# A change to a kernel

A Trainium2 kernel in Tile. Each change is traced through the code before it is run; then its result is given, and at the end why.

## The inputs

From the reference program:

~~~python
D_MODEL = 2048
BATCH = 1
SEQ = 256
DEPTH = 1
MEM_LEN = 256
LRU_WIDTH = D_MODEL // 2
LRU_BLOCKS = 8
LRU_BLOCK_DIM = LRU_WIDTH // LRU_BLOCKS
LRU_CONV_WIDTH = 4
LRU_C = 8.0
NSA_HEADS = 8
NSA_KV_HEADS = 2
NSA_HEAD_DIM = (D_MODEL // 4) // NSA_HEADS
CMP_STRIDE = 16
CMP_BLOCK = 2 * CMP_STRIDE
SLC_BLOCK = 64
N_SELECT = 16
WINDOW = 512
Q_BLOCK = 128
MEM_HEADS = 4
MEM_HEAD_DIM = (D_MODEL // 4) // MEM_HEADS
D_FF = ((8 * D_MODEL // 3) + 255) // 256 * 256
FFN_CONV_WIDTH = 3
LN_EPS = 1e-5
NEG_INF = -1e30
FORCE_SCORE = 1e9
kernel_name = 'hymba_style_lru_nsa_memxattn_convffn_deepnorm'
~~~

The reference program's inputs, by name, type and shape:

~~~text
x: float32 [1, 256, 2048]
mem: float32 [1, 256, 2048]
ln_in_g: float32 [2048]
ln_in_b: float32 [2048]
w_in: float32 [1, 2048, 3864]
lru_conv_w: float32 [1, 4, 1024]
lru_conv_b: float32 [1, 1024]
lru_wa: float32 [1, 8, 128, 128]
lru_ba: float32 [1, 8, 128]
lru_wx: float32 [1, 8, 128, 128]
lru_bx: float32 [1, 8, 128]
lru_lam: float32 [1, 1024]
cmp_pe_k: float32 [1, 32, 64]
cmp_w1_k: float32 [1, 32, 64, 64]
cmp_w2_k: float32 [1, 64, 64]
cmp_pe_v: float32 [1, 32, 64]
cmp_w1_v: float32 [1, 32, 64, 64]
cmp_w2_v: float32 [1, 64, 64]
w_mem_kv: float32 [1, 2048, 1024]
w_out: float32 [1, 2048, 2048]
ln1_g: float32 [1, 2048]
ln1_b: float32 [1, 2048]
ffn_w_up: float32 [1, 2048, 11264]
ffn_conv_w: float32 [1, 3, 11264]
ffn_conv_b: float32 [1, 11264]
ffn_w_down: float32 [1, 5632, 2048]
ln2_g: float32 [1, 2048]
ln2_b: float32 [1, 2048]
~~~

## The kernel

This version passes the check below.

~~~python
import math
from collections import deque
from contextlib import ExitStack
import concourse.bass as bass
import concourse.tile as tile
from concourse import mybir
from concourse._compat import with_exitstack
import concourse._compat as _compat
def _warn_once_fixed(msg, *args, **kwargs):
    kwargs.pop("level", None)
    pass
_compat.warn_once_per_call_stack = _warn_once_fixed
_compat.log.warn_once_per_call_stack = _warn_once_fixed
try:
    import concourse.bass as _b
    _b.log.warn_once_per_call_stack = _warn_once_fixed
except Exception:
    pass
F32 = mybir.dt.float32
F32R = mybir.dt.float32r
BF = mybir.dt.bfloat16
AF = mybir.ActivationFunctionType
OP = mybir.AluOpType
AX = mybir.AxisListType
PSUM = bass.MemoryType.PSUM
D = 2048
S = 256
KT = D // 128
DFF = 5632
FB = DFF // 128
NE = 1024
NVG = 280
ALPHA = math.sqrt(math.sqrt(2.0))
EPS = 1e-5
NSA_SCALE = 64 ** -0.5
MEM_SCALE = 128 ** -0.5
_P = {}
_off = 0
for _n, _w in (("ln1_g", 16), ("ln1_b", 16), ("fcw", 264), ("fcb", 88), ("ident", 128),
               ("lnin_g", 16), ("lnin_b", 16), ("convw", 32), ("convb", 8), ("ba", 8), ("bx", 8),
               ("lam", 8), ("pek", 16), ("pev", 16), ("diag", 256), ("cmask", 120),
               ("cvalid", 2), ("w2k", 128), ("w2v", 128)):
    _P[_n] = slice(_off, _off + _w)
    _off += _w
NP = _off
NP1 = _P["convw"].start
@with_exitstack
def hymba_layer(ctx, tc, x, memT, params, rows, wab, w1, wmem, win, wvg, wout, wup, wdn, out):
    nc = tc.nc
    V, A, G, T = nc.vector, nc.scalar, nc.gpsimd, nc.tensor
    fix = ctx.enter_context(tc.tile_pool(name="fix", bufs=1))
    ws = ctx.enter_context(tc.tile_pool(name="ws", bufs=3))
    sm = ctx.enter_context(tc.tile_pool(name="sm", bufs=4))
    pp = ctx.enter_context(tc.tile_pool(name="pp", bufs=2, space=PSUM))
    mixstack = ExitStack()
    mx = mixstack.enter_context(tc.tile_pool(name="mx", bufs=1))
    ctx.enter_context(tc.manual_schedule())
    prm = fix.tile([128, NP1], F32, name="prm")
    negh = fix.tile([128, 1], F32, name="negh")
    identb = fix.tile([128, 128], BF, name="identb")
    diagb = fix.tile([128, 2, 128], BF, name="diagb")
    cmaskb = fix.tile([128, 2, 4, 2, 15], BF, name="cmaskb")
    st1 = [fix.tile([128, 24], F32, name="st%d" % i) for i in range(2)]
    fix.tile([128, 64], F32, name="gap0")
    hq = [fix.tile([128, 4, S], F32R, name="h%d" % i) for i in range(8)]
    def hH(kt, cols=slice(0, S)):
        return hq[kt // 4][:, kt % 4, cols]
    def hL(kt, cols=slice(0, S)):
        return hq[4 + kt // 4][:, kt % 4, cols]
    res = fix.tile([128, 2, D], F32, name="res")
    fix.tile([128, 16], F32, name="gap1")
    sm.tile([128, 112], F32, name="gap2", bufs=1)
    oH = mx.tile([128, KT, S], F32R, name="oH")
    oL = mx.tile([128, KT, S], F32R, name="oL")
    for n in ("lruR", "lruI", "lruT", "qmem", "kmem", "vmem", "qn", "xc0", "xc1"):
        mx.tile([128, 4, S], F32, name=n)
    prm2 = mx.tile([128, NP - NP1], F32, name="prm2")
    ident = prm[:, _P["ident"]]
    def P(name, i=0, n=1):
        s = _P[name].start + i
        return prm[:, s:s + n] if s < NP1 else prm2[:, s - NP1:s - NP1 + n]
    RAW = 4
    LOOK = 2
    steps = []
    def chunk(src, n, mm, after=None, split=True, parts=1, alt=None, late=False):
        steps.append(dict(src=src, n=n, mm=mm, after=after, split=split, parts=parts, alt=alt, late=late))
    state = {"i": 0, "load": 0, "high": 0, "low": 0}
    raws, splits = {}, {}
    def pieces(j):
        n, p = steps[j]["n"], steps[j]["parts"]
        return [slice(a * n // p, (a + 1) * n // p) for a in range(p)]
    def load_part(j, a):
        if a == 0:
            raws[j] = ws.tile([128, NE], F32, name="raw", bufs=RAW)
        s = pieces(j)[a]
        nc.sync.dma_start(raws[j][:, s], steps[j]["src"][:, s])
    def load(j):
        for a in range(steps[j]["parts"]):
            load_part(j, a)
        if j in extra:
            extra.pop(j)()
    def part_tile(j, k, name, bufs):
        if steps[j]["alt"]:
            pool, names = steps[j]["alt"]
            return pool().tile([128, NE], F32R, name=names[k])
        return ws.tile([128, NE], F32R, name=name, bufs=bufs)
    def high_part(j):
        if not steps[j]["split"]:
            splits[j] = [raws[j], None]
            return
        h = part_tile(j, 0, "wH", 4)
        for s in pieces(j):
            A.activation(h[:, s], raws[j][:, s], AF.Copy)
        splits[j] = [h, None]
    def low_part(j):
        r = raws.pop(j)
        if steps[j]["split"]:
            l = part_tile(j, 1, "wL", 3)
            for s in pieces(j):
                V.tensor_sub(l[:, s], r[:, s], splits[j][0][:, s].bitcast(F32))
            splits[j][1] = l
    def upto(what, j, f):
        while state[what] < min(j + 1, len(steps)):
            f(state[what])
            state[what] += 1
    def advance():
        j = state["i"] + LOOK
        for k in (j, j + 1):
            upto("load", k + RAW - 1, load)
            upto("high", k, high_part)
            upto("low", k - 1, low_part)
    bg = deque()
    live = []
    width = {"n": 1}
    def pump(rounds):
        for _ in range(rounds):
            if len(live) < width["n"] and bg:
                live.append(bg.popleft())
            for g in list(live):
                try:
                    next(g)
                except StopIteration:
                    live.remove(g)
    def drain():
        while bg or live:
            pump(1)
    def run(end, rounds):
        while state["i"] < end:
            i = state["i"]
            if not steps[i]["late"]:
                advance()
            h, l = splits.pop(i)
            steps[i]["mm"](h, l)
            if steps[i]["late"]:
                advance()
            if steps[i]["after"]:
                steps[i]["after"]()
            state["i"] += 1
            pump(rounds)
    def split_act(dh, dl, src):
        A.activation(dh, src, AF.Copy)
        V.tensor_sub(dl, src, dh.bitcast(F32))
    def t_mm(acc, h, l, kts, first, last):
        n = len(kts)
        for a, kt in enumerate(kts):
            w = h[:, a * 128:(a + 1) * 128]
            T.matmul(acc, w, hH(kt), start=(first and a == 0), stop=False, skip_group_check=True)
            T.matmul(acc, w, hL(kt), start=False, stop=False, skip_group_check=True)
        for a, kt in enumerate(kts):
            T.matmul(acc, l[:, a * 128:(a + 1) * 128], hH(kt), start=False,
                     stop=(last and a == n - 1), skip_group_check=True)
    def m_mm(acc, m, h, l, xh, xl, kts, N, first, last):
        n = len(kts)
        ms = slice(m * 128, (m + 1) * 128)
        for a, kt in enumerate(kts):
            w = slice(a * N, (a + 1) * N)
            T.matmul(acc, xh(kt, ms), h[:, w], start=(first and a == 0), stop=False)
            T.matmul(acc, xl(kt, ms), h[:, w], start=False, stop=False)
        for a, kt in enumerate(kts):
            T.matmul(acc, xh(kt, ms), l[:, a * N:(a + 1) * N], start=False, stop=(last and a == n - 1))
    def rstd_of(st, nblk):
        mv = sm.tile([128, 2], F32, name="mv")
        V.bn_aggr(mv, st[:, :nblk * 6])
        rs = sm.tile([128, 2], F32, name="rs")
        V.tensor_scalar(rs[:, 0:1], mv[:, 1:2], EPS, None, op0=OP.add)
        G.tensor_tensor(rs[:, 1:2], rs[:, 0:1], negh, op=OP.pow)
        return mv, rs
    def normalise(dst, src, mv, rs):
        V.tensor_scalar(dst, src, mv[:, 0:1], rs[:, 1:2], op0=OP.subtract, op1=OP.mult)
    mraw = {}
    def aH(kt, cols):
        return oH[:, kt, cols]
    def aL(kt, cols):
        return oL[:, kt, cols]
    def mem_load(q, a=0, n=4):
        if a == 0:
            mraw[q] = mx.tile([128, 4, S], F32, name=("lruR", "lruI")[q % 2])
        nc.sync.dma_start(mraw[q][:, a:a + n, :], memT[:, q * 4 + a:q * 4 + a + n, :])
    def mem_split(q, s):
        ks = slice(q * 4 + s * 2, q * 4 + s * 2 + 2)
        split_act(oH[:, ks, :], oL[:, ks, :], mraw[q][:, s * 2:s * 2 + 2, :])
    def x_load(q):
        m, c = divmod(q, 2)
        nc.sync.dma_start(res[:, m, c * NE:(c + 1) * NE], x[m * 128:(m + 1) * 128, c * NE:(c + 1) * NE])
    extra = {3: lambda: mem_load(1), 4: lambda: x_load(0), 5: lambda: x_load(1), 6: lambda: mem_load(2),
             8: lambda: nc.sync.dma_start(prm, params[:, :NP1]), 9: lambda: x_load(2), 10: lambda: x_load(3),
             11: lambda: mem_load(3), 13: lambda: nc.sync.dma_start(prm2, params[:, NP1:])}
    V.memset(negh, -0.5)
    kmem = mx.tile([128, 4, S], F32, name="kmem")
    vmem = mx.tile([128, 2, 512], F32, name="vmem")
    qms = {}
    macc = {}
    def mem_chunk(p):
        def mk(h, l):
            if p == 0:
                for b in range(2):
                    macc["k", b] = pp.tile([128, 2, S], F32, name="acc", bufs=3)
            if p == 0:
                mem_split(0, 1)
            if p % 2 == 1 and p < 7:
                mem_split(p // 2 + 1, 0)
                mem_split(p // 2 + 1, 1)
            for w, part in ((h, 0), (h, 1), (l, 0)):
                for e in range(2):
                    kt = 2 * p + e
                    for b in range(4):
                        T.matmul(macc["k", b // 2][:, b % 2, :], w[:, e * 512 + b * 128:e * 512 + b * 128 + 128],
                                 (oL if part else oH)[:, kt, :],
                                 start=(kt == 0 and w is h and part == 0 and b % 2 == 0),
                                 stop=(kt == KT - 1 and w is l), skip_group_check=True)
        def mvv(h, l):
            if p == 0:
                macc["v", 0] = pp.tile([128, 512], F32, name="acc", bufs=3)
                macc["v", 1] = pp.tile([128, 512], F32, name="o", bufs=1)
            for m in range(2):
                m_mm(macc["v", m], m, h, l, aH, aL, (2 * p, 2 * p + 1), 512, p == 0, p == 7)
        def done_k():
            A.activation(kmem[:, 0:2, :], macc["k", 0], AF.Copy)
            V.tensor_copy(kmem[:, 2:4, :], macc["k", 1])
        def done_v():
            A.activation(vmem[:, 0, :], macc["v", 0], AF.Copy)
            V.tensor_copy(vmem[:, 1, :], macc["v", 1])
        chunk(wmem[p, 0], NE, mk, done_k if p == 7 else None, parts=(2 if p == 0 else 1))
        chunk(wmem[p, 1], NE, mvv, done_v if p == 7 else None)
    for p in range(8):
        mem_chunk(p)
    n_mem = len(steps)
    gb = {}
    def load_gb(pool, names, which):
        for a in range(2):
            for c in range(2):
                t = pool.tile([128, NE], F32, name=names[a * 2 + c])
                G.dma_start(t, bass.AP(tensor=rows.tensor, offset=rows.offset + (2 * which + a) * D + c * NE,
                                       ap=[[0, 128], [1, NE]]))
                gb[a, c] = t
    def gain_bias(eng, gap=False):
        for m in range(2):
            for c in range(2):
                s = res[:, m, c * NE:(c + 1) * NE]
                eng.tensor_mul(s, s, gb[0, c])
                yield
                if gap:
                    yield
                eng.tensor_add(s, s, gb[1, c])
                yield
                if gap:
                    yield
    def to_hT(tp, kt0, nk, cols, g, b, eng):
        n = cols.stop - cols.start
        t = sm.tile([128, 2, S], F32, name="tn", bufs=2)
        tv = t.rearrange("p a b -> p (a b)")[:, :nk * n].rearrange("p (a b) -> p a b", b=n)
        for a in range(nk):
            if eng == "V":
                V.tensor_scalar(tv[:, a, :], tp[:, a, :], P(g, kt0 + a), P(b, kt0 + a), op0=OP.mult, op1=OP.add)
            else:
                A.activation(tv[:, a, :], tp[:, a, :], AF.Identity, scale=P(g, kt0 + a), bias=P(b, kt0 + a))
        k = kt0 % 4
        split_act(hq[kt0 // 4][:, k:k + nk, cols], hq[4 + kt0 // 4][:, k:k + nk, cols], tv)
    def transposed(m, kt0, nk, tag):
        tp = pp.tile([128, 4, 128], F32, name=tag, bufs={"acc": 3, "sc": 2, "tp": 2, "o": 1}[tag])
        for b in range(nk):
            T.transpose(tp[:, b, :], res[:, m, (kt0 + b) * 128:(kt0 + b + 1) * 128], ident)
        return tp
    def ln_in(m, engs):
        st = sm.tile([128, 24], F32, name="st", bufs=2)
        for a in range(4):
            V.bn_stats(st[:, a * 6:(a + 1) * 6], res[:, m, a * 512:(a + 1) * 512])
        yield
        mv, rs = rstd_of(st, 4)
        for a in range(2):
            s = res[:, m, a * NE:(a + 1) * NE]
            normalise(s, s, mv, rs)
            yield
        for q in range(4):
            tp = transposed(m, 4 * q, 4, ("tp", "sc")[m])
            to_hT(tp, 4 * q, 4, slice(m * 128, (m + 1) * 128), "lnin_g", "lnin_b", engs[q])
            yield
    def win_blocks(cols, done, interleave=False):
        cur = {}
        def half(a, col, hf):
            def mm(h, l):
                if hf == 0:
                    cur[a] = pp.tile([128, S], F32, name="acc", bufs=3)
                t_mm(cur[a], h, l, list(range(hf * 8, hf * 8 + 8)), hf == 0, hf == 1)
            chunk(win[col, hf], NE, mm, (lambda: done(a, cur[a])) if hf else None)
        order = [(a, hf) for a in range(len(cols)) for hf in range(2)]
        if interleave:
            order = [(a, hf) for hf in range(2) for a in range(len(cols))]
        for a, hf in order:
            half(a, cols[a], hf)
    def done_qmem(a, bank):
        if a == 0:
            qms[0] = mx.tile([128, 4, S], F32, name="qmem")
        A.activation(qms[0][:, a, :], bank, AF.Copy)
        bg.append(mem_attention(a))
    xc = {}
    def done_lrux(a, bank):
        if a % 4 == 0:
            xc[a // 4] = mx.tile([128, 4, S], F32, name="xc%d" % (a // 4))
        t = xc[a // 4][:, a % 4, :]
        src = bank
        cw = lambda k: P("convw", a * 4 + k)
        A.activation(t, src, AF.Identity, scale=cw(3), bias=P("convb", a))
        for k in (2, 1, 0):
            s = 3 - k
            V.scalar_tensor_tensor(t[:, s:], src[:, :S - s], cw(k), t[:, s:], op0=OP.mult, op1=OP.add)
    qns = {}
    def done_q(a, bank):
        if a == 0:
            qns[0] = mx.tile([128, 4, S], F32, name="qn")
        A.activation(qns[0][:, a, :], bank, AF.Copy)
        for g in range(2):
            bg.append(nsa_head(0, g, a))
        if a == 3:
            bg.append(nsa_cmp(0))
            for g in range(2):
                for j in range(4):
                    bg.append(nsa_head(1, g, j))
            bg.append(nsa_cmp(1))
    blkt = {}
    def done_cmp(a, bank):
        src = bank.rearrange("p (n l two) -> p n l two", l=8, two=2)
        bt = mx.tile([128, 16, 2, 15], F32, name="P", bufs=5)
        blkt[a] = bt
        pe = "pek" if a == 0 else "pev"
        for g in range(2):
            for par in range(2):
                q = slice(par * 64, par * 64 + 64)
                for hb in range(2):
                    V.tensor_tensor(
                        bt[q, hb * 8:hb * 8 + 8, g, :].rearrange("p l n -> p n l"),
                        src[g * 64:g * 64 + 64, hb:hb + 15, :, par],
                        P(pe, hb * 8, 8)[q][:, None, :].to_broadcast([64, 15, 8]), op=OP.add)
    kk = mx.tile([128, 2, 2, S], F32, name="kk")
    V.memset(kk, 0.0)
    def done_kk(a, bank):
        for g in range(2):
            r = slice(g * 64, g * 64 + 64)
            A.activation(kk[r, g, a, :], bank[r], AF.Copy)
    vvs = {}
    def vv_zero():
        vvs[0] = mx.tile([128, 2, 2, 2, 128], F32, name="lruI")
        V.memset(vvs[0], 0.0)
    gates = mx.tile([128, 2, 24], F32, name="gates")
    vacc = {}
    def done_vg():
        for m in range(2):
            src = vacc[m][:, :256].rearrange("p (b g d) -> p b g d", b=2, g=2)
            for g in range(2):
                A.activation(vvs[0][:, g, m, :, g * 64:g * 64 + 64], src[:, :, g, :], AF.Copy)
        for m in range(2):
            A.activation(gates[:, m, :], vacc[m][:, 256:NVG], AF.Exp, scale=-1.0)
        V.tensor_scalar(gates, gates, 1.0, None, op0=OP.add)
        V.reciprocal(gates, gates)
    def vg_chunks():
        k0 = 0
        for a in range(6):
            kts = list(range(k0, min(k0 + 3, KT)))
            k0 += 3
            def mm(h, l, kts=kts):
                for m in range(2):
                    if kts[0] == 0:
                        vacc[m] = pp.tile([128, NVG], F32, name="acc", bufs=3)
                    m_mm(vacc[m], m, h, l, hH, hL, kts, NVG, kts[0] == 0, kts[-1] == KT - 1)
            chunk(wvg[:, kts[0]:kts[-1] + 1, :].rearrange("p a b -> p (a b)"), len(kts) * NVG, mm,
                  done_vg if kts[-1] == KT - 1 else None)
    kcmp = mx.tile([128, 32], F32, name="kcmp")
    vcmp = mx.tile([128, 128], F32, name="vcmp")
    hidv = mx.tile([64, 2, 4, 2, 16], F32, name="hidv")
    hidk = mx.tile([64, 32], F32, name="hidk")
    def cmp_mm(a):
        def mm(w, _):
            ps = pp.tile([128, 512], F32, name="tp", bufs=2)
            for l2 in range(16):
                T.matmul(ps[:64, :30], w[:, l2 * 64:(l2 + 1) * 64],
                         blkt[a][:, l2].rearrange("p g n -> p (g n)"), start=(l2 == 0), stop=(l2 == 15))
            bg.appendleft(cmp_rest(a, ps))
        return mm
    def cmp_rest(a, ps):
        if a == 0:
            A.activation(hidk[:, :30], ps[:64, :30], AF.Gelu_apprx_tanh)
        else:
            for g in range(2):
                A.activation(hidv[:, g, :, g, 0:15],
                             ps[:64, g * 15:(g + 1) * 15][:, None, :].to_broadcast([64, 4, 15]), AF.Gelu_apprx_tanh)
        yield
        ps2 = pp.tile([128, 512], F32, name="tp", bufs=2)
        if a == 0:
            T.matmul(ps2[:, :30], P("w2k", 0, 128)[:64], hidk[:, :30], start=True, stop=True)
            for g in range(2):
                r = slice(g * 64, g * 64 + 64)
                V.tensor_copy(kcmp[r, g * 15:(g + 1) * 15], ps2[r, g * 15:(g + 1) * 15])
        else:
            for g in range(2):
                T.matmul(ps2[:, g * 64:(g + 1) * 64], hidv[:, g].rearrange("p j a n -> p (j a n)"),
                         P("w2v", 0, 64)[:64], start=True, stop=True, skip_group_check=True)
            V.tensor_copy(vcmp, ps2[:, :128])
        yield
    ygs = {}
    def done_lruy(a, bank):
        if a % 4 == 0:
            ygs[a // 4] = mx.tile([128, 4, S], F32, name=("qmem", "kmem")[a // 4])
        V.tensor_copy(ygs[a // 4][:, a % 4, :], bank)
    def lru_out(bt):
        y = ygs[bt]
        f = lambda t: t.rearrange("p a b -> p (a b)")
        A.activation(f(y), f(y), AF.Gelu_apprx_tanh)
        yield
        for c in range(5):
            if c < 4:
                V.tensor_mul(y[:, c], y[:, c], xc[bt][:, c])
                A.activation(oH[:, bt * 4 + c, :], y[:, c], AF.Copy)
            if c:
                V.tensor_sub(oL[:, bt * 4 + c - 1, :], y[:, c - 1], oH[:, bt * 4 + c - 1, :].bitcast(F32))
            yield
    C_LRUX, C_LRUY, C_Q, C_KC, C_KK, C_QM = 0, 8, 16, 20, 22, 24
    win_blocks(range(C_KC, C_KC + 2), done_cmp, interleave=True)
    chunk(w1[0], NE, cmp_mm(0), split=False)
    win_blocks(range(C_KK, C_KK + 2), done_kk)
    chunk(w1[1], NE, cmp_mm(1), split=False)
    vg_chunks()
    n_kv = len(steps)
    win_blocks(range(C_Q, C_Q + 4), done_q)
    win_blocks(range(C_QM, C_QM + 4), done_qmem)
    win_blocks(range(C_LRUX, C_LRUX + 8), done_lrux)
    n_lrux = len(steps)
    win_blocks(range(C_LRUY, C_LRUY + 8), done_lruy)
    n_lruy = len(steps)
    def mem_attention(h):
        qmem = qms[0]
        if True:
            s = pp.tile([128, 2, S], F32, name="sc", bufs=2)
            for q in range(2):
                T.matmul(s[:, q, :], qmem[:, h, q * 128:(q + 1) * 128], kmem[:, h, :], start=True, stop=True,
                         skip_group_check=True)
            yield
            w = sm.tile([128, 8], F32, name="sw", bufs=6)
            V.reduce_max(w[:, 0:2], s, axis=AX.X)
            V.tensor_scalar(w[:, 2:4], w[:, 0:2], -MEM_SCALE, None, op0=OP.mult)
            e = mx.tile([128, 2, S], F32, name="P", bufs=5)
            for q in range(2):
                A.activation(e[:, q, :], s[:, q, :], AF.Exp, bias=w[:, 2 + q:3 + q], scale=MEM_SCALE,
                             accum_out=w[:, 4 + q:5 + q])
            yield
            V.reciprocal(w[:, 6:8], w[:, 4:6])
            for q in range(2):
                V.tensor_scalar(e[:, q, :], e[:, q, :], w[:, 6 + q:7 + q], None, op0=OP.mult)
            yield
            tp = pp.tile([128, 2, S], F32, name="tp", bufs=2)
            for k in range(2):
                for q in range(2):
                    T.transpose(tp[:, k, q * 128:(q + 1) * 128], e[:, q, k * 128:(k + 1) * 128], ident)
            pT = mx.tile([128, 2, S], F32, name="PT", bufs=3)
            A.activation(pT, tp, AF.Copy)
            yield
            o = pp.tile([128, 512], F32, name="o", bufs=1)
            for k in range(2):
                T.matmul(o[:, :S], vmem[:, k, h * 128:(h + 1) * 128], pT[:, k, :], start=(k == 0), stop=(k == 1))
            split_act(oH[:, 12 + h, :], oL[:, 12 + h, :], o[:, :S])
            yield
    cv = mx.tile([128, 2, 8], F32, name="cv")
    def lru_consts():
        t = mx.tile([128, 6, 8], F32, name="lc")
        lam = P("lam", 0, 8)
        ab, e, z, z2, s, den = (t[:, i, :] for i in range(6))
        V.tensor_scalar(z, lam, -1.0, None, op0=OP.mult)
        V.tensor_tensor(ab, z, lam, op=OP.max)
        A.activation(e, ab, AF.Exp, scale=-1.0)
        V.tensor_scalar(den, e, 2.0, None, op0=OP.add)
        V.reciprocal(den, den)
        yield
        V.tensor_scalar(ab, z, 0.0, None, op0=OP.max)
        V.tensor_mul(z, e, den)
        V.tensor_mul(z2, z, z)
        V.tensor_scalar(s, z2, 1.0 / 17, 1.0 / 15, op0=OP.mult, op1=OP.add)
        for k in (13, 11, 9, 7, 5, 3, 1):
            V.tensor_mul(s, s, z2)
            V.tensor_scalar(s, s, 1.0 / k, None, op0=OP.add)
            if k % 4 == 3:
                yield
        V.tensor_mul(s, s, z)
        V.scalar_tensor_tensor(s, s, 2.0, ab, op0=OP.mult, op1=OP.add)
        V.tensor_scalar(cv[:, 0, :], s, -8.0, None, op0=OP.mult)
        V.tensor_scalar(cv[:, 1, :], s, 8.0, None, op0=OP.mult)
        yield
    wabt = mx.tile([128, 2, 8, 128], F32, name="wab")
    nb_ = mx.tile([128, 16], F32, name="nb")
    def lru_batch(bt):
        r = mx.tile([128, 4, S], F32, name="lruR")
        i_ = mx.tile([128, 4, S], F32, name="lruI")
        t = mx.tile([128, 4, S], F32, name="lruT")
        x_ = xc[bt]
        f = lambda t: t.rearrange("p a b -> p (a b)")
        for b in range(4):
            blk = bt * 4 + b
            g = pp.tile([128, 2, S], F32, name="sc", bufs=2)
            for w in range(2):
                T.matmul(g[:, w, :], wabt[:, w, blk, :], x_[:, b, :], start=True, stop=True, skip_group_check=True)
            yield
            A.activation(r[:, b, :], g[:, 0, :], AF.Sigmoid, bias=P("ba", blk))
            A.activation(i_[:, b, :], g[:, 1, :], AF.Sigmoid, bias=P("bx", blk))
            A.activation(t[:, b, :], r[:, b, :], AF.Tanh, scale=cv[:, 1, blk:blk + 1])
            yield
        for b in range(4):
            blk = bt * 4 + b
            V.tensor_mul(i_[:, b, :], i_[:, b, :], x_[:, b, :])
            A.activation(r[:, b, :], r[:, b, :], AF.Exp, scale=cv[:, 0, blk:blk + 1])
            yield
        for b in range(4):
            sq = mx.tile([128, S], F32, name="sq")
            V.tensor_mul(sq, r[:, b, :], r[:, b, :])
            V.scalar_tensor_tensor(t[:, b, :], sq, 1.0, t[:, b, :], op0=OP.add, op1=OP.mult)
            yield
        A.activation(f(t), f(t), AF.Sqrt)
        yield
        for b in range(4):
            V.tensor_mul(i_[:, b, :], i_[:, b, :], t[:, b, :])
            V.tensor_tensor_scan(x_[:, b, :], r[:, b, :], i_[:, b, :], 0.0, op0=OP.mult, op1=OP.add)
            yield
    pcd = mx.tile([128, 4, 128], F32, name="pcd")
    pc = mx.tile([128, 128], F32, name="pc")
    outs = {}
    def nsa_gates(q, g):
        return gates[:, q, g * 12:(g + 1) * 12].rearrange("p (j c) -> p j c", c=3)
    def nsa_cmp(q):
        qn = qns[0]
        qs = slice(q * 128, (q + 1) * 128)
        s = pp.tile([128, 512], F32, name="sc", bufs=2)
        sv = s[:, :120].rearrange("p (a n) -> p a n", n=15)
        T.matmul(s[:, :120], identb, cmaskb[:, q].rearrange("p j g n -> p (j g n)"), start=True, stop=False,
                 skip_group_check=True)
        for j in range(4):
            T.matmul(s[:, j * 30:(j + 1) * 30], qn[:, j, qs], kcmp[:, :30], start=False, stop=True,
                     skip_group_check=True)
        yield
        w = sm.tile([128, 24], F32, name="cw", bufs=2)
        cs = sm.tile([128, 8, 15], F32, name="cs", bufs=2)
        V.reduce_max(w[:, 0:8], sv, axis=AX.X)
        V.tensor_tensor(cs, sv, w[:, 0:8][:, :, None].to_broadcast([128, 8, 15]), op=OP.subtract)
        A.activation(cs, cs, AF.Exp, scale=NSA_SCALE)
        yield
        V.reduce_sum(w[:, 8:16], cs, axis=AX.X)
        V.reciprocal(w[:, 8:16], w[:, 8:16])
        V.scalar_tensor_tensor(w[:, 16:24].rearrange("p (j g) -> p j g", j=4),
                               w[:, 8:16].rearrange("p (j g) -> p j g", j=4), P("cvalid", q),
                               gates[:, q, :].rearrange("p (g j c) -> p j g c", g=2, c=3)[:, :, :, 0],
                               op0=OP.mult, op1=OP.mult)
        V.tensor_tensor(pc.rearrange("p (a n) -> p a n", n=16)[:, :, :15], cs,
                        w[:, 16:24][:, :, None].to_broadcast([128, 8, 15]), op=OP.mult)
        yield
        tp = pp.tile([128, 4, 128], F32, name="tp", bufs=2)
        T.transpose(tp[:, 0, :], pc, ident)
        for j in range(4):
            r = slice(j * 32, j * 32 + 32)
            A.activation(pcd[r, j, :], tp[r, 0, :], AF.Copy)
        yield
        T.matmul(outs[q].rearrange("p a b -> p (a b)"), vcmp, pcd.rearrange("p a b -> p (a b)"), start=False, stop=True,
                 skip_group_check=True)
        split_act(oH[:, 8:12, q * 128:(q + 1) * 128], oL[:, 8:12, q * 128:(q + 1) * 128], outs[q])
        yield
    def nsa_head(q, g, j):
        qn = qns[0]
        qs = slice(q * 128, (q + 1) * 128)
        nk = (q + 1) * 128
        s = pp.tile([128, 2, S], F32, name="sc", bufs=2)
        T.matmul(s[:, :, :nk], qn[:, j, qs], kk[:, g, :, :nk], start=True, stop=False, skip_group_check=True)
        T.matmul(s[:, :, nk - 128:nk], identb, diagb, start=False, stop=True, skip_group_check=True)
        yield
        w = sm.tile([128, 10], F32, name="sw", bufs=6)
        e = mx.tile([128, 2, S], F32, name="P", bufs=5)
        V.reduce_max(w[:, 0:2], s[:, :, :nk], axis=AX.X)
        V.tensor_scalar(w[:, 2:4], w[:, 0:2], -NSA_SCALE, None, op0=OP.mult)
        for b in range(2):
            A.activation(e[:, b, :nk], s[:, b, :nk], AF.Exp, bias=w[:, 2 + b:3 + b], scale=NSA_SCALE,
                         accum_out=w[:, 4 + b:5 + b])
        yield
        V.reciprocal(w[:, 6:8], w[:, 4:6])
        V.tensor_mul(w[:, 8:10], w[:, 6:8], nsa_gates(q, g)[:, j, 1:3])
        for b in range(2):
            V.tensor_scalar(e[:, b, :nk], e[:, b, :nk], w[:, 8 + b:9 + b], None, op0=OP.mult)
        yield
        tp = pp.tile([128, 4, 128], F32, name="tp", bufs=2)
        n = 2 * (q + 1)
        for b in range(2):
            for k in range(q + 1):
                T.transpose(tp[:, b * (q + 1) + k, :], e[:, b, k * 128:(k + 1) * 128], ident)
        pT = mx.tile([128, 4, 128], F32, name="PT", bufs=3)
        A.activation(pT[:, :n], tp[:, :n], AF.Copy)
        yield
        first = q not in outs
        if first:
            outs[q] = pp.tile([128, 4, 128], F32, name="o", bufs=1)
        for b in range(2):
            for k in range(q + 1):
                T.matmul(outs[q][:, j, :], vvs[0][:, g, k, b, :], pT[:, b * (q + 1) + k, :],
                         start=(first and b == 0 and k == 0), stop=(b == 1 and k == q), skip_group_check=True)
        yield
    KORD = [12, 13, 14, 15, 8, 9, 10, 11, 0, 1, 2, 3, 4, 5, 6, 7]
    def residual(acc, m, nb, st):
        cs = slice(nb * 512, (nb + 1) * 512)
        V.scalar_tensor_tensor(res[:, m, cs], res[:, m, cs], ALPHA, acc, op0=OP.mult, op1=OP.add)
        V.bn_stats(st[:, nb * 6:(nb + 1) * 6], res[:, m, cs])
    HOLD = 5
    def proj(nk2, kord, src, xh, xl, first_half, both, alt, between):
        for nb in range(4):
            accs = {}
            hold = []
            for c in range(nk2):
                def mm(h, l, c=c, nb=nb, accs=accs, hold=hold):
                    if c == 0:
                        accs[0] = pp.tile([128, 512], F32, name="acc", bufs=3)
                        accs[1] = pp.tile([128, 512], F32, name="sc", bufs=2)
                    m_mm(accs[0], 0, h, l, xh, xl, kord[2 * c:2 * c + 2], 512, c == 0, c == nk2 - 1)
                    hold.append((h, l, c))
                    if nb == 3 and nk2 - HOLD <= c < nk2 - 1:
                        return
                    if c == nk2 - 1:
                        first_half(nb, accs[0])
                    for a, (h2, l2, c2) in enumerate(hold):
                        m_mm(accs[1], 1, h2, l2, xh, xl, kord[2 * c2:2 * c2 + 2], 512, c2 == 0, c2 == nk2 - 1)
                        if nb == 3 and c == nk2 - 1:
                            between(a)
                    hold.clear()
                k = c - (nk2 - HOLD + 1)
                chunk(src[nb, kord[2 * c] // 2], NE, mm,
                      (lambda nb=nb, accs=accs: both(nb, accs[1])) if c == nk2 - 1 else None,
                      alt=(alt[0], alt[1][2 * k:2 * k + 2]) if nb == 3 and k >= 0 else None)
    def ln1_first(nb, acc):
        residual(acc, 0, nb, st1[0])
        if nb == 3:
            mv, rs = rstd_of(st1[0], 4)
            for a in range(4):
                s = res[:, 0, a * 512:(a + 1) * 512]
                normalise(s, s, mv, rs)
    tps, tns = {}, {}
    def aff(m, kt0, nk, eng):
        tp = tps.pop((m, kt0))
        t = mx.tile([128, nk, 128], F32, name="P" if nk == 4 else "PT", bufs=5 if nk == 4 else 3)
        tns[m, kt0] = t
        for a in range(nk):
            if eng == "V":
                V.tensor_scalar(t[:, a, :], tp[:, a, :], P("ln1_g", kt0 + a), P("ln1_b", kt0 + a), op0=OP.mult, op1=OP.add)
            else:
                A.activation(t[:, a, :], tp[:, a, :], AF.Identity, scale=P("ln1_g", kt0 + a), bias=P("ln1_b", kt0 + a))
    def hpart(off, m, kt0, nk):
        return hq[off + kt0 // 4][:, kt0 % 4:kt0 % 4 + nk, m * 128:(m + 1) * 128]
    def hi(m, kt0, nk):
        A.activation(hpart(0, m, kt0, nk), tns[m, kt0], AF.Copy)
    def lo(m, kt0, nk):
        V.tensor_sub(hpart(4, m, kt0, nk), tns.pop((m, kt0)), hpart(0, m, kt0, nk).bitcast(F32))
    def ln1_between(a):
        if a == 2:
            tps[0, 0] = transposed(0, 0, 4, "tp")
            tps[0, 4] = transposed(0, 4, 4, "tp")
        if a == 3:
            tps[0, 8] = transposed(0, 8, 4, "o")
            tps[0, 12] = transposed(0, 12, 4, "acc")
            aff(0, 0, 4, "A")
            aff(0, 4, 4, "V")
            hi(0, 0, 4)
            aff(0, 8, 4, "V")
            hi(0, 4, 4)
            lo(0, 0, 4)
            hi(0, 8, 4)
            aff(0, 12, 4, "A")
            hi(0, 12, 4)
    tail = {}
    def ln1_both(nb, acc):
        residual(acc, 1, nb, st1[1])
        if nb == 3:
            tail["g"] = ln1_tail()
            next(tail["g"])
    def ln1_tail():
        mv, rs = rstd_of(st1[1], 4)
        lo(0, 4, 4)
        nmr = sm.tile([128, 1], F32, name="nmr")
        V.scalar_tensor_tensor(nmr, mv[:, 0:1], -1.0, rs[:, 1:2], op0=OP.mult, op1=OP.mult)
        blk = [res[:, 1, a * 512:(a + 1) * 512] for a in range(4)]
        normalise(blk[0], blk[0], mv, rs)
        A.activation(blk[2], blk[2], AF.Identity, scale=rs[:, 1:2], bias=nmr)
        A.activation(blk[3], blk[3], AF.Identity, scale=rs[:, 1:2], bias=nmr)
        normalise(blk[1], blk[1], mv, rs)
        tags = ["tp", "tp", "acc", "o"]
        def tr(u):
            tps[1, 2 * u] = transposed(1, 2 * u, 2, tags[u % 4])
        for u in range(4):
            tr(u)
        aff(1, 0, 2, "V")
        aff(1, 2, 2, "A")
        aff(1, 4, 2, "V")
        tr(4)
        tr(5)
        todo = {0: [], 1: [(aff, 6, "A")], 2: [(aff, 8, "V")], 3: [(aff, 10, "A")], 4: [(aff, 12, "V")],
                5: [(aff, 14, "A")], 6: [], 7: []}
        for u in range(8):
            yield
            hi(1, 2 * u, 2)
            lo(1, 2 * u, 2)
            for f, kt, eng in todo[u]:
                f(1, kt, 2, eng)
            if u in (0, 1):
                tr(6 + u) if u == 0 else None
            if u == 2:
                tr(7)
            if u == 3:
                lo(0, 8, 4)
            if u == 5:
                lo(0, 12, 4)
    proj(8, KORD, wout, aH, aL, ln1_first, ln1_both,
         (lambda: mx, ("lruR", "lruI", "lruT", "qmem", "kmem", "vmem", "qn", "xc0")), ln1_between)
    n_out = len(steps)
    acts = {}
    ffs = {}
    def up_pair(i):
        cur = {}
        def mm_of(u, hf):
            def mm(h, l):
                if hf == 0:
                    cur[u] = pp.tile([128, S], F32, name=("acc", "sc")[u], bufs=(3, 2)[u])
                if i:
                    t_mm(cur[u], h, l, list(range(hf * 8, hf * 8 + 8)), hf == 0, hf == 1)
                    return
                for a in range(4):
                    if hf == 0:
                        next(tail["g"], None)
                    t_mm(cur[u], h[:, a * 256:], l[:, a * 256:], [hf * 8 + 2 * a, hf * 8 + 2 * a + 1],
                         hf == 0 and a == 0, hf == 1 and a == 3)
            return mm
        def after_of(u):
            def after():
                if u == 0:
                    cur["t"] = sm.tile([128, 2, S], F32, name="tn", bufs=2)
                t = cur["t"][:, u, :]
                src = cur[u]
                cb = u * FB + i
                A.activation(t, src, AF.Identity, scale=P("fcw", cb * 3 + 2), bias=P("fcb", cb))
                for k in (1, 0):
                    s = 2 - k
                    V.scalar_tensor_tensor(t[:, s:], src[:, :S - s], P("fcw", cb * 3 + k), t[:, s:],
                                           op0=OP.mult, op1=OP.add)
                if u == 0:
                    A.activation(t, t, AF.Gelu_apprx_tanh)
                else:
                    V.tensor_mul(t, t, cur["t"][:, 0, :])
                    split_act(acts["H"][:, i, :], acts["L"][:, i, :], t)
            return after
        order = [(0, 0), (1, 0), (0, 1), (1, 1)] if i == 0 else [(0, 0), (0, 1), (1, 0), (1, 1)]
        for u, hf in order:
            chunk(wup[2 * i + u, hf], NE, mm_of(u, hf), after_of(u) if hf else None, late=(i == 0 and hf == 0))
    for i in range(FB):
        up_pair(i)
    n_up = len(steps)
    st2 = st1
    def ln2_half(m, nb, acc):
        residual(acc, m, nb, st2[m])
        if nb < 3:
            return
        mv, rs = rstd_of(st2[m], 4)
        rm = res[:, m]
        cols = [slice(a * 512, (a + 1) * 512) for a in range(4)]
        gs = [gb[0, a // 2][:, (a % 2) * 512:(a % 2) * 512 + 512] for a in range(4)]
        bs = [gb[1, a // 2][:, (a % 2) * 512:(a % 2) * 512 + 512] for a in range(4)]
        def times_gain(a):
            V.scalar_tensor_tensor(rm[:, cols[a]], rm[:, cols[a]], mv[:, 0:1], gs[a], op0=OP.subtract, op1=OP.mult)
        def plus_bias(a):
            V.scalar_tensor_tensor(rm[:, cols[a]], rm[:, cols[a]], rs[:, 1:2], bs[a], op0=OP.mult, op1=OP.add)
            nc.sync.dma_start(out[m * 128:(m + 1) * 128, cols[a]], rm[:, cols[a]])
        times_gain(0)
        times_gain(1)
        for a in range(4):
            plus_bias(a)
            if a < 2:
                times_gain(a + 2)
    proj(FB // 2, list(range(FB)), wdn, lambda kt, c: acts["H"][:, kt, c], lambda kt, c: acts["L"][:, kt, c],
         lambda nb, acc: ln2_half(0, nb, acc), lambda nb, acc: ln2_half(1, nb, acc),
         (lambda: fix, ["h%d" % i for i in range(8)]), lambda a: None)
    mem_load(0, 0, 2)
    load_part(0, 0)
    load_part(0, 1)
    mem_load(0, 2, 2)
    state["load"] = 1
    V.memset(kcmp, 0.0)
    V.memset(pcd, 0.0)
    V.memset(pc, 0.0)
    V.memset(hidv, 0.0)
    mem_split(0, 0)
    run(5, 0)
    width["n"] = 2
    bg.append(ln_in(0, "AAAA"))
    run(10, 1)
    bg.append(ln_in(1, "AVAV"))
    run(n_mem + 2, 1)
    drain()
    load_gb(mx, ("xc0", "xc1", "lruT", "lruR"), 0)
    G.dma_start(wabt, wab)
    G.tensor_copy(identb, ident)
    G.tensor_copy(diagb, P("diag", 0, 256).rearrange("p (a b) -> p a b", a=2))
    for g in range(2):
        G.tensor_copy(cmaskb[:, :, :, g, :], P("cmask", 0, 120).rearrange("p (q j n) -> p q j n", q=2, j=4))
    run(n_mem + 6, 0)
    vv_zero()
    bg.append(gain_bias(V, True))
    bg.append(lru_consts())
    width["n"] = 2
    run(n_kv, 1)
    width["n"] = 8
    run(n_lrux, 1)
    drain()
    width["n"] = 1
    bg.append(lru_batch(0))
    bg.append(lru_batch(1))
    run(n_lruy, 3)
    bg.append(lru_out(0))
    bg.append(lru_out(1))
    run(n_lruy + 4, 3)
    drain()
    run(n_out + 2, 0)
    mixstack.close()
    ff = ctx.enter_context(tc.tile_pool(name="ff", bufs=1))
    ffs["pool"] = ff
    acts["H"] = ff.tile([128, FB, S], F32R, name="actH")
    acts["L"] = ff.tile([128, FB, S], F32R, name="actL")
    load_gb(ff, ("g0", "g1", "b0", "b1"), 1)
    run(n_up + 1, 0)
    bg.append(gain_bias(V))
    run(n_up + 12, 1)
    load_gb(ff, ("g0", "g1", "b0", "b1"), 2)
    run(len(steps), 0)
def _layout(a):
    import numpy as np
    f = {k: np.asarray(v) for k, v in a.items()}
    L = {k: (v[0] if k not in ("x", "mem", "ln_in_g", "ln_in_b") else v) for k, v in f.items()}
    c = np.ascontiguousarray
    pc = lambda v: v.reshape(-1, 128).T
    def blocks(w):
        K, N = w.shape
        return c(w.reshape(2, K // 256, 128, N // 128, 128).transpose(3, 0, 2, 1, 4).reshape(N // 128, 2, 128, -1))
    def rowpairs(w):
        K, N = w.shape
        return c(w.reshape(K // 256, 2, 128, N // 512, 512).transpose(3, 0, 2, 1, 4).reshape(N // 512, K // 256, 128, -1))
    win = L["w_in"]
    o = np.cumsum([0, 1024, 1024, 512, 128, 128, 128, 128, 128, 128, 24, 512])
    part = [win[:, o[i]:o[i + 1]] for i in range(11)]
    q = part[2].reshape(D, 2, 4, 64).transpose(0, 2, 1, 3).reshape(D, 512)
    tcols = np.concatenate([part[0], part[1], q, part[3], part[4], part[5], part[7], part[10]], axis=1)
    vg = np.concatenate([part[6], part[8], part[9]], axis=1)
    wout = L["w_out"]
    wo = np.concatenate([wout[:1024], wout[1024:1536].reshape(2, 4, 64, D).transpose(1, 0, 2, 3).reshape(512, D),
                         wout[1536:]], axis=0)
    mkv = L["w_mem_kv"].reshape(8, 2, 128, 2, 512).transpose(0, 3, 2, 1, 4).reshape(8, 2, 128, 1024)
    up = L["ffn_w_up"].reshape(D, 2, FB, 128).transpose(0, 2, 1, 3).reshape(D, 2 * DFF)
    par = np.zeros((128, NP), np.float32)
    put = lambda n, v: par.__setitem__((slice(None, v.shape[0]), _P[n]), v)
    put("lnin_g", pc(L["ln_in_g"]))
    put("lnin_b", pc(L["ln_in_b"]))
    put("ln1_g", pc(L["ln1_g"]))
    put("ln1_b", pc(L["ln1_b"]))
    put("convw", L["lru_conv_w"].reshape(4, 8, 128).transpose(2, 1, 0).reshape(128, 32))
    put("convb", pc(L["lru_conv_b"]))
    put("ba", L["lru_ba"].T)
    put("bx", L["lru_bx"].T)
    put("lam", pc(L["lru_lam"]))
    pe = lambda v: v.reshape(16, 2, 64).transpose(1, 2, 0).reshape(128, 16)
    put("pek", pe(L["cmp_pe_k"]))
    put("pev", pe(L["cmp_pe_v"]))
    put("fcw", L["ffn_conv_w"].reshape(3, 88, 128).transpose(2, 1, 0).reshape(128, 264))
    put("fcb", pc(L["ffn_conv_b"]))
    put("ident", np.eye(128, dtype=np.float32))
    neg = np.float32(-1e30)
    diag = np.where(np.tri(128, dtype=bool), np.float32(0), neg)
    put("diag", np.concatenate([diag, diag], axis=1))
    t = np.arange(S).reshape(2, 128)
    end = np.arange(15) * 16 + 31
    cm = np.where(end[None, None, :] <= t[:, :, None], np.float32(0), neg)
    put("cmask", np.tile(cm[:, :, None, :], (1, 1, 4, 1)).transpose(1, 0, 2, 3).reshape(128, 120))
    put("cvalid", (t >= end[0]).astype(np.float32).T)
    put("w2k", np.concatenate([L["cmp_w2_k"], L["cmp_w2_k"]], axis=1))
    put("w2v", np.concatenate([L["cmp_w2_v"], L["cmp_w2_v"]], axis=1))
    rows = np.stack([L["ln_in_g"], L["ln_in_b"], L["ln1_g"], L["ln1_b"], L["ln2_g"], L["ln2_b"]])
    w1 = lambda v: v.reshape(16, 2, 64, 64).transpose(1, 2, 0, 3).reshape(128, 1024)
    return [
        ("x", c(L["x"][0])),
        ("memT", c(L["mem"][0].T.reshape(KT, 128, S).transpose(1, 0, 2))),
        ("params", par),
        ("rows", c(rows)),
        ("wab", c(np.stack([L["lru_wa"], L["lru_wx"]]).transpose(2, 0, 1, 3))),
        ("w1", c(np.stack([w1(L["cmp_w1_k"]), w1(L["cmp_w1_v"])]))),
        ("wmem", c(mkv)),
        ("win", blocks(tcols)),
        ("wvg", c(vg.reshape(KT, 128, NVG).transpose(1, 0, 2))),
        ("wout", rowpairs(wo)),
        ("wup", blocks(up)),
        ("wdn", rowpairs(L["ffn_w_down"])),
    ]
def kernel(**inputs):
    import numpy as _np
    import concourse.bacc as _bacc
    import concourse.tile as _tile
    from concourse import mybir as _mybir
    from concourse.bass_utils import run_bass_kernel_spmd as _run
    nc = _bacc.Bacc("TRN2", target_bir_lowering=False, num_devices=1)
    arrays, args = {}, []
    for name, a in _layout(inputs):
        arrays[f"in_{name}_dram"] = a
        args.append(nc.dram_tensor(f"in_{name}_dram", a.shape, _mybir.dt.from_np(a.dtype), kind="ExternalInput").ap())
    args.append(nc.dram_tensor("out_0_dram", (S, D), F32, kind="ExternalOutput").ap())
    with _tile.TileContext(nc) as tc:
        hymba_layer(tc, *args)
    r = _run(nc, [arrays], core_ids=[0])
    return r.results[0]["out_0_dram"].reshape(1, S, D)
~~~

## The check

Each version is built for the chip and then run in the instruction-level simulator with its race detector on. The run must end, and the outputs must be finite and agree with the reference within bounds. A version can fail by a data race, a semaphore race, a deadlock, NaN or inf, wrong values, a read of memory that it has not written, or a refusal by the build. The simulator fills memory that was never written with NaN and refuses most reads of bytes that still belong to an earlier tile. Tile gives a tile its slot at its first write; tiles of one tag take their slots in the order in which the code first writes them, while other ready work may be reordered; a deadlock over slots is found when the kernel is built.

## Change 1, to the kernel above

~~~diff
--- before.py
+++ after.py
@@ -81,6 +81,7 @@
         return prm[:, s:s + n] if s < NP1 else prm2[:, s - NP1:s - NP1 + n]
     RAW = 4
     LOOK = 2
+    AWAY = (6, 8)
     steps = []
     def chunk(src, n, mm, after=None, split=True, parts=1, alt=None, late=False):
         steps.append(dict(src=src, n=n, mm=mm, after=after, split=split, parts=parts, alt=alt, late=late))
@@ -103,6 +104,8 @@
         if steps[j]["alt"]:
             pool, names = steps[j]["alt"]
             return pool().tile([128, NE], F32R, name=names[k])
+        if n_out + AWAY[0] <= j < n_out + AWAY[1]:
+            return ffs["away"].pop(0)
         return ws.tile([128, NE], F32R, name=name, bufs=bufs)
     def high_part(j):
         if not steps[j]["split"]:
@@ -840,6 +843,9 @@
     ffs["pool"] = ff
     acts["H"] = ff.tile([128, FB, S], F32R, name="actH")
     acts["L"] = ff.tile([128, FB, S], F32R, name="actL")
+    ff.tile([128, 20], F32, name="gap3")
+    ffs["away"] = [ff.tile([128, NE], F32R, name="aw%d" % k) for k in range(2 * (AWAY[1] - AWAY[0]))]
+    ff.tile([128, 108], F32, name="gap4")
     load_gb(ff, ("g0", "g1", "b0", "b1"), 1)
     run(n_up + 1, 0)
     bg.append(gain_bias(V))
~~~

### Trace

1. The diff, hunk by hunk.
   - `AWAY = (6, 8)`: a constant naming step offsets 6 and 7 after `n_out`.
   - `part_tile`: for `n_out + 6 <= j < n_out + 8` it returns `ffs["away"].pop(0)` in place of a `ws` tile of tag `wH` or `wL`.
   - After `acts["L"]`: `gap3` (20 floats), four tiles `aw0`..`aw3` of [128, 1024] F32R and `gap4` (108 floats), all in pool `ff` with bufs=1. PSUM banks and explicit semaphores are untouched.

2. Does the list exist before its first pop? `run(n_out + 2, 0)` precedes the creation of `ff`. Its last trip has i = n_out+1, so `j = state["i"] + LOOK` = n_out+3 and k reaches n_out+4. `high_part` therefore goes no further than n_out+4. Step n_out+6 is first split at i = n_out+3, inside `run(n_up + 1, 0)`, which follows the list's creation. `n_out` is bound before any `run`. Closed.

3. Does the number of pops match? Steps n_out+6 and n_out+7 belong to `up_pair(1)`, with split=True and alt=None. Each pops once in `high_part` and once in `low_part`: four pops in all, and the list has 2*(8-6) = 4 entries. At i = n_out+3, high reaches n_out+6 and low n_out+5; at the next trip high reaches n_out+7 and low n_out+6. So the order is H6, H7, L6, L7, four distinct tiles. Closed.

4. Are the operands legal and written first? ScalarE writes `h[:, s]` over all 1024 columns from `raws[j]`, and VectorE writes `l[:, s]` from raw and h, both in SBUF. The shape and dtype equal those of the `wH`/`wL` tiles. `t_mm` then reads the same objects through `splits.pop(i)`. Each aw tile is used once, so no slot wait arises. Closed.

5. Does `ff` still fit? Added growth is 4*4096 = 16384 bytes per partition plus the gaps, so the pools are summed in bytes, padded to 32.
   - `fix`: prm has NP1 = 16+16+264+88+128+16+16 = 544 floats, 2176. Then negh 32, identb 256, diagb 512, cmaskb 480, st0/st1 192, gap0 256, h0..h7 32768, res 16384, gap1 64. Total 53120.
   - `ws`: raw 4, wH 4, wL 3, so 11*4096 = 45056. The raw, wH and wL tags stay in use, so nothing shrinks.
   - `sm`: gap2 448, mv 128, rs 128, st 192, tn 4096, sw 6*64 = 384, cw 192, cs 960, nmr 128. Total 6656.
   - `fix` + `ws` + `sm` = 104832.
   - Old `ff`: actH 44*256*4 = 45056, actL 45056, g0/g1/b0/b1 16384. Total 106496.

6. The old total in the FFN phase is 104832 + 106496 = 211328. The Trainium skill's SBUF page gives 224 KiB active per partition and about 208 KiB usable after the 16 KiB DMA-descriptor scratch: 212992. The old version has 1664 bytes left. The scratch cannot be disregarded here, since `load_gb` issues `G.dma_start`, whose descriptor rings live in it.

7. As a check of the count, the `mx` phase: oH/oL 32768, nine 4096 tiles 36864, prm2 2944, P 10240, PT 6144, kk 4096, gates 192, kcmp 128, vcmp 512, hidv 1024, hidk 128, cv 64, lc 192, wab 8192, nb 64, sq 1024, pcd 2048, pc 512. That is 107136, and with 104832 it makes 211968, under 212992 by 1024. The passing kernel fits in both phases, which agrees with the limit.

8. The new `ff`: 106496 + gap3 96 + 16384 + gap4 448 = 123424. The total is 228256, which is 15264 bytes over 212992. Could lazy slots or unwritten gaps rescue it? Dropping every gap tile (256, 64, 448, 96, 448) saves 1312 and leaves 226944, still over.

9. Could other memory be released by then? `mixstack.close()` has already given back `mx`, and that room is what `ff` takes. `fix`, `ws` and `sm` live in `ctx` to the end. Inside `ff`, each name is its own tag with its own slot, and the acts are needed through the down projection. The total fits only if the 16 KiB scratch were not reserved (229376).

10. Weighing: the indexing, pop order and data flow of the new tiles hold. The certain fault on any schedule is space: `ff` needs 123424 bytes where 108160 remain. The forecast is that the build refuses the kernel for lack of SBUF space before anything runs. The remaining doubt is the exact size of the reserved scratch.

Verdict before the run: the build refuses it (chance of passing: 9 in 100).

### Result

The version was refused by the build.

~~~text
ValueError: Not enough space for pool "ff" with 120.53125 kb per partition, max_allocated=0 in MemoryType.SB. There was 105.46875 kb per partition left
  Pool allocated at kernel.py:842
  line 934, in kernel: hymba_layer(tc, *args)
~~~

## Trying a fix

Step 8 found this: its 123424 bytes for `ff` are the message's 120.53125 kb. The message's 105.46875 kb left is 108000 bytes, not step 10's 108160. The repair must give `aw0` to `aw3` room already counted; the slots of `g0`, `g1`, `b0`, `b1` are free until loaded.

~~~diff
--- before.py
+++ after.py
@@ -845,6 +845,7 @@
     acts["L"] = ff.tile([128, FB, S], F32R, name="actL")
     ff.tile([128, 20], F32, name="gap3")
-    ffs["away"] = [ff.tile([128, NE], F32R, name="aw%d" % k) for k in range(2 * (AWAY[1] - AWAY[0]))]
+    ffs["away"] = [ff.tile([128, NE], F32R, name=n) for n in ("g0", "g1", "b0", "b1")]
     ff.tile([128, 108], F32, name="gap4")
+    run(n_out + AWAY[1], 0)
     load_gb(ff, ("g0", "g1", "b0", "b1"), 1)
     run(n_up + 1, 0)
~~~

`ff` falls by 16384 to 107040 bytes, 960 under the 108000 left, with both gaps kept. Steps n_out+6 and n_out+7 write and read the four tiles before `load_gb` writes the same tags, and `gain_bias` starts only after n_up+1. The new risk is slot order; the tag `lruR` already serves F32 and F32R tiles in turn, and the Pool queue waits only on earlier matmuls, so a pass is expected. Chance of passing: 92 in 100.

The patched version passed the check.

The run confirms that `ff` fits and that the shared slots bring no deadlock or race; the patched version was not run on a chip. The patch cures the fault for the check and keeps the separate tiles. It gives up issuing the first `load_gb` into `ff` before step n_out+2; it now follows step n_out+7. "Waits only on earlier matmuls" is false: VectorE's `tensor_sub` writes or reads these tiles too. The gaps' use stays untested.

## Why change 1 failed

Before the change, what protected `ff` was the absence of the new tiles: 106496 bytes fitted in the room left, with 1504 to spare. The message gives the rule: a pool must fit in what the open pools leave. The padding comes from the description of the pools. The patched version adds no slot for the split tiles: each tag has one slot, and `load_gb` fills it after the last use of the tile written there before.

On a chip. The build refuses this version, so no program exists and nothing reaches a chip.

The trace in hindsight. The forecast was right. Steps 5 to 8 decided it, and step 8's 123424 matches the message to the byte. Step 6's "has 1664 bytes left" is false: 108000 − 106496 = 1504. Step 7's "under 212992 by 1024" gives the wrong margin: with its 107136 for `mx`, 108000 leaves 864. Step 8's "15264 bytes over" should be 15424, and step 10's "108160 remain" should be 108000. All four share one 160-byte gap between 212992 − 104832 and the message. The printed lines do not show whether the limit or the sum of the earlier pools causes it. The room left agrees with about 16 KiB being withheld for the scratch, but with that gap unexplained its exact size stays open. The result does show that gap tiles nobody writes still count in the pool. The patched version keeps both of them and fits.

To carry over. When a change makes a pool larger, by tiles with new names, larger tiles or more bufs, add up that pool in padded bytes, unwritten gap tiles included, against what the pools still open leave.
